# A change to a kernel

A Trainium2 kernel in Tile. Each change is traced through the code before it is run; then its result is given, and at the end why.

## The inputs

From the reference program:

~~~python
D_MODEL = 2048
BATCH = 1
SEQ = 512
DEPTH = 2
DEC_BATCH = 1
DEC_SEQ = 64
PAST_LEN = 128
CHUNK = 64
N_MIXERS = 2
N_A_LAYERS = (DEPTH + 1) // 2
N_B_LAYERS = DEPTH // 2
EPS = 1e-6
NEG_INF = -1e30
A_HEADS = 16
A_HEAD_DIM = D_MODEL // A_HEADS
A_WIDTH = A_HEADS * A_HEAD_DIM
A_LEFT_CHUNKS = 8
A_WINDOW = A_LEFT_CHUNKS * CHUNK
A_BAND = A_WINDOW + CHUNK
REL_CLIP = 128
A_SCALE = A_HEAD_DIM ** -0.5
B_HEADS = 16
B_NOPE = 128
B_ROPE = 64
B_V = 128
B_QK = B_NOPE + B_ROPE
B_Q_RANK = D_MODEL // 4
B_KV_RANK = 512
B_WIDTH = B_HEADS * B_V
B_IN = B_Q_RANK + B_KV_RANK + B_ROPE + B_WIDTH
B_SCALE = B_QK ** -0.5
ROPE_THETA = 10000.0
Q_BLOCK = 128
kernel_name = 'hybrid_chunkband_mla_streaming_step'
_drawn_inputs = setup_inputs
def setup_inputs(seed: int = 0) -> dict:
    key = jax.random.key(seed)
    ks = jax.random.split(key, 26)
    f32 = jnp.float32
    def nrm(k, shape, scale):
        return jax.random.normal(k, shape, f32) * scale
    def gain(k, shape):
        return 1.0 + 0.01 * jax.random.normal(k, shape, f32)
    a_cache = min(A_WINDOW, PAST_LEN)
    na, nb = N_A_LAYERS, N_B_LAYERS
    return {
        'x_prompt': nrm(ks[0], (BATCH, SEQ, D_MODEL), 1.0),
        'x_sample': nrm(ks[1], (DEC_BATCH, DEC_SEQ, D_MODEL), 1.0),
        'cache_a_k': nrm(ks[2], (na, DEC_BATCH, a_cache, A_HEADS, A_HEAD_DIM), 1.0),
        'cache_a_v': nrm(ks[3], (na, DEC_BATCH, a_cache, A_HEADS, A_HEAD_DIM), 1.0),
        'cache_b_ckv': nrm(ks[4], (nb, DEC_BATCH, PAST_LEN, B_KV_RANK), 1.0),
        'cache_b_krope': nrm(ks[5], (nb, DEC_BATCH, PAST_LEN, B_ROPE), 1.0),
        'a_ln': gain(ks[6], (na, D_MODEL)),
        'w_a_in': nrm(ks[7], (na, D_MODEL, 4 * A_WIDTH), D_MODEL ** -0.5),
        'a_q_norm': gain(ks[8], (na, A_HEAD_DIM)),
        'a_k_norm': gain(ks[9], (na, A_HEAD_DIM)),
        'a_rel_bias': nrm(ks[10], (na, A_HEADS, 2 * REL_CLIP + 1), 0.2),
        'w_a_out': nrm(ks[11], (na, A_WIDTH, D_MODEL), A_WIDTH ** -0.5),
        'b_ln': gain(ks[12], (nb, D_MODEL)),
        'w_b_in': nrm(ks[13], (nb, D_MODEL, B_IN), D_MODEL ** -0.5),
        'b_q_a_norm': gain(ks[14], (nb, B_Q_RANK)),
        'w_b_uq': nrm(ks[15], (nb, B_Q_RANK, B_HEADS * B_QK), B_Q_RANK ** -0.5),
        'b_kv_a_norm': gain(ks[16], (nb, B_KV_RANK)),
        'w_b_uk': nrm(ks[17], (nb, B_KV_RANK, B_HEADS * B_NOPE), B_KV_RANK ** -0.5),
        'w_b_uv': nrm(ks[18], (nb, B_KV_RANK, B_HEADS * B_V), B_KV_RANK ** -0.5),
        'b_q_nope_norm': gain(ks[19], (nb, B_NOPE)),
        'b_k_nope_norm': gain(ks[20], (nb, B_NOPE)),
        'b_q_rope_norm': gain(ks[21], (nb, B_ROPE)),
        'b_k_rope_norm': gain(ks[22], (nb, B_ROPE)),
        'w_b_out': nrm(ks[23], (nb, B_WIDTH, D_MODEL), B_WIDTH ** -0.5),
    }
def setup_inputs(seed=0):
    import zlib
    import numpy as np
    out = dict(_drawn_inputs(seed))
    spreads = {}
    factors = {'a_ln': 5.536,
     'a_q_norm': 8.0,
     'a_k_norm': 5.043,
     'a_rel_bias': 4.244,
     'b_ln': 5.72,
     'b_q_a_norm': 8.0,
     'b_kv_a_norm': 5.603,
     'b_q_nope_norm': 8.0,
     'b_k_nope_norm': 8.0,
     'b_q_rope_norm': 8.0,
     'b_k_rope_norm': 6.953,
     'cache_a_k': 8.0,
     'cache_a_v': 8.0}
    for name, (base, spread) in spreads.items():
        noise = np.random.default_rng([zlib.crc32(name.encode()), seed]).standard_normal(out[name].shape)
        drawn = base * np.exp(spread * noise) if base else spread * noise
        out[name] = __import__('jax').numpy.asarray(drawn.astype(out[name].dtype))
    for name, factor in factors.items():
        out[name] = (out[name] * factor).astype(out[name].dtype)
    return out
~~~

## The kernel

This version passes the check below.

~~~python
import numpy as np
import concourse.bass as bass
import concourse.tile as tile
from concourse import mybir
F32 = mybir.dt.float32
F32R = mybir.dt.float32r
AF = mybir.ActivationFunctionType
ALU = mybir.AluOpType
P = 128
D = 2048
KT = 16
NS = 64
NP = 512
N = NS + NP
NC = 128
NK = NC + N
PK = NC + NS
H = 16
EPS = 1e-6
BIG = 1e30
HUGE = 3e38
A_SCALE = 128 ** -0.5
B_SCALE = 192 ** -0.5
WH = 512
G_LNA, G_LNB, G_CQ, G_CKV, G_AQ, G_AK, G_QN, G_KN, G_QR, G_KR = 0, 16, 32, 36, 40, 41, 42, 43, 44, 45
N_G = 46
class Order:
    def __init__(self, slots):
        self.now = 0.0
        self.free = {t: [0.0] * n for t, n in slots.items()}
        self.streams = []
        self.count = 0
    def spawn(self, rank, gen):
        self.streams.append([rank, self.count, gen, 0.0])
        self.count += 1
        self.streams.sort(key=lambda s: s[:2])
    def ready_at(self, w):
        if w is None:
            return 0.0
        if isinstance(w, str):
            return min(self.free[w])
        if callable(w):
            return 0.0 if w() else None
        return w
    def run(self):
        while self.streams:
            at = [(self.ready_at(s[3]), s) for s in self.streams]
            at = [(t, s) for t, s in at if t is not None]
            assert at, "streams wait for each other"
            go = next((s for t, s in at if t <= self.now), None)
            if go is None:
                self.now = min(t for t, _ in at)
                continue
            try:
                go[3] = next(go[2])
            except StopIteration:
                self.streams.remove(go)
    def take(self, tag):
        f = self.free[tag]
        f[f.index(min(f))] = float("inf")
    def give(self, tag, after):
        f = self.free[tag]
        f[f.index(float("inf"))] = self.now + after
class Weights:
    def __init__(self, load, parts, ahead):
        self.load, self.parts, self.ahead = load, list(parts), ahead
        self.next, self.got = 0, []
    def prefetch(self, n):
        while len(self.got) < n and self.next < len(self.parts):
            self.got.append(self.load(*self.parts[self.next]))
            self.next += 1
    def get(self):
        self.prefetch(self.ahead + 1)
        return self.got.pop(0)
def build(tc, xT, wa_in, wa_out, wb_in, wuqk, wuqr, wuv, wb_out, kcT, vc, ckvcT, krcT, gains, rtab,
          ident, cosT, sinT, yT, kT, vT, ckvT, krT):
    nc = tc.nc
    nc.scalar.preload_act_table_set("natural_log_exp_and_others")
    with tc.manual_schedule(engines={mybir.EngineType.PE}):
        encoder(tc, xT, wa_in, wa_out, wb_in, wuqk, wuqr, wuv, wb_out, kcT, vc, ckvcT, krcT, gains, rtab,
                ident, cosT, sinT, yT, kT, vT, ckvT, krT)
def encoder(tc, xT, wa_in, wa_out, wb_in, wuqk, wuqr, wuv, wb_out, kcT, vc, ckvcT, krcT, gains, rtab,
            ident, cosT, sinT, yT, kT, vT, ckvT, krT):
    nc = tc.nc
    ACT = nc.scalar
    V = nc.vector
    od_ = Order({"mm": 2, "st": 1, "x": 2})
    def pool(name, bufs=1, side="left", space=None):
        kw = dict(name=name, bufs=bufs)
        if space is None:
            kw["side"] = side
            kw["reuse_waits"] = "tile"
        else:
            kw["space"] = space
        g = tc.tile_pool(**kw)
        return g, g.__enter__()
    def close(g):
        g.__exit__(None, None, None)
    g_d, dram = pool("dram", space=bass.MemoryType.DRAM)
    g_p, psum = pool("psum", space=bass.MemoryType.PSUM)
    g_c, cp = pool("const")
    g_w, wp = pool("weights")
    x1d = dram.tile([D, N], F32, name="x1d")
    od = dram.tile([D, N], F32, name="od")
    qrd = dram.tile([D, N], F32, name="qrd")
    def ps_of(tag, name):
        od_.take(tag)
        if tag == "x":
            return psum.tile([P, 512], F32, tag="x", bufs=2, name=name)
        return psum.tile([P, 2, 512], F32, tag=tag, bufs=2 if tag == "mm" else 1, name=name)
    def two(ap):
        return ap.rearrange("p (c n) -> p c n", c=2)
    def matmul(out, lhs, rhs, start, stop):
        n = rhs.shape[-1]
        if rhs.dtype == F32R:
            od_.now += (n / 2.4 + 3) / 1e3 if n >= 256 else 0.213
        else:
            od_.now += 4 * (max(n, 128) / 2.4 + 2) / 1e3
        nc.tensor.matmul(out, lhs, rhs, start=start, stop=stop)
    def transpose(out, in_):
        od_.now += 0.109
        nc.tensor.transpose(out=out, in_=in_, identity=idt)
    idt = cp.tile([P, P], F32, name="idt")
    gn = cp.tile([P, N_G], F32, name="gn")
    nc.gpsimd.dma_start(gn, gains)
    nc.gpsimd.dma_start(idt, ident)
    ones = cp.tile([P, P], F32R, name="ones")
    V.memset(ones.bitcast(F32), 1.0)
    blk = cp.tile([P, P], F32R, name="blk")
    V.memset(blk.bitcast(F32), 0.0)
    V.memset(blk[0:64, 0:64].bitcast(F32), 1.0)
    V.memset(blk[64:128, 64:128].bitcast(F32), 1.0)
    gs = cp.tile([P, 8], F32, name="gs")
    epst = cp.tile([P, 1], F32, name="epst")
    V.memset(epst, EPS)
    onet = cp.tile([P, 1], F32, name="onet")
    V.memset(onet, 1.0)
    def gain(col, to, factor):
        V.tensor_scalar_mul(gs[:, to:to + 1], gn[:, col:col + 1], factor)
        return gs[:, to:to + 1]
    gaq = gain(G_AQ, 0, A_SCALE / 256)
    gak = gain(G_AK, 1, -1.0 / 256)
    gqn = gain(G_QN, 2, B_SCALE / 256)
    gkn = gain(G_KN, 3, -1.0 / 256)
    gqr = gain(G_QR, 4, B_SCALE / 128)
    gkr = gain(G_KR, 5, -1.0 / 128)
    gkva = cp.tile([P, 4], F32, name="gkva")
    V.tensor_scalar_mul(gkva, gn[:, G_CKV:G_CKV + 4], -1.0 / 1024)
    def split(src, hi, lo):
        ACT.copy(hi, src)
        V.tensor_tensor(out=lo, in0=src, in1=hi.bitcast(F32), op=ALU.subtract)
    def split_g(src, col, hi, lo):
        ACT.activation(hi, src, AF.Identity, scale=col)
        V.scalar_tensor_tensor(out=lo, in0=src, scalar=col, in1=hi.bitcast(F32),
                               op0=ALU.mult, op1=ALU.subtract)
    def wload(src, name):
        raw = wp.tile([P, WH], F32, tag="wraw", bufs=3, name=name + "r")
        hi = wp.tile([P, WH], F32R, tag="whi", bufs=4, name=name + "h")
        lo = wp.tile([P, WH], F32R, tag="wlo", bufs=4, name=name + "l")
        nc.sync.dma_start(raw, src)
        split(raw, hi, lo)
        return hi, lo
    def parts_of(w2d, tiles, name, n=4):
        for m in tiles:
            for part in range(n):
                yield w2d[m * P:(m + 1) * P, part * WH:(part + 1) * WH], f"{name}{m}_{part}"
    def mm3(out, lhs, rhs, first, last):
        for j, (a, b) in enumerate(((0, 0), (0, 1), (1, 0))):
            for c in range(len(out)):
                matmul(out[c], lhs[a], rhs[c][b], start=first and j == 0, stop=last and j == 2)
    def proj(ps, ws, xs, width, nkt=KT, before=None):
        hh = width // 2
        for kt in range(nkt):
            if kt % 4 == 0:
                hi, lo = ws.get()
            if before is not None:
                yield from before(kt)
            s = slice(kt % 4 * P, kt % 4 * P + P)
            mm3([ps[:, c, :hh] for c in range(2)], (hi[:, s], lo[:, s]),
                [[x[:, c * hh:(c + 1) * hh] for x in xs[kt]] for c in range(2)], kt == 0, kt == nkt - 1)
            yield None
    def square_sum(acc, src, tp, w, first, name):
        if first:
            ACT.activation(acc, src, AF.Square)
            return
        sq = tp("sq", F32, name + "sq")[:, :w]
        ACT.activation(sq, src, AF.Square)
        V.tensor_tensor(out=acc, in0=acc, in1=sq, op=ALU.add)
    def col_sums(sq, tp, w, ones_ap, name, wait=2.0):
        sh = tp("sqh", F32R, name + "sh")[:, :w]
        sl = tp("sql", F32R, name + "sl")[:, :w]
        split(sq, sh, sl)
        h = w // 2
        yield od_.now + wait
        yield "st"
        st = ps_of("st", name + "st")
        for j, s in enumerate((sh, sl)):
            for c in range(2):
                matmul(st[:, c, :h], ones_ap, s[:, c * h:(c + 1) * h], start=j == 0, stop=j == 1)
        return st
    def squares(src, tp, w, ones_ap, name):
        sq = tp("sq", F32, name + "sq")[:, :w]
        ACT.activation(sq, src, AF.Square)
        return (yield from col_sums(sq, tp, w, ones_ap, name, L_SQ))
    def rnorm(st, n, tp, w, name, base=None, coef=None, xq=None):
        h = w // 2
        y = tp("y0", F32, name + "y")[:, :w]
        t = tp("t", F32, name + "t")[:, :w]
        plain = base is None and xq is None
        if plain:
            ACT.activation(two(y), st[:, :, :h], AF.Ln, scale=1.0 / n, bias=epst[:, 0:1])
        else:
            if base is None:
                V.tensor_scalar_add(two(xq), st[:, :, :h], n * EPS)
            else:
                xq = tp("sq", F32, name + "xq")[:, :w]
                V.scalar_tensor_tensor(out=two(xq), in0=two(base), scalar=coef, in1=st[:, :, :h],
                                       op0=ALU.mult, op1=ALU.add)
            ACT.activation(y, xq, AF.Ln, scale=1.0 / n)
        ACT.activation(y, y, AF.Exp, scale=-0.5)
        ACT.activation(t, y, AF.Square)
        if plain:
            V.scalar_tensor_tensor(out=two(t), in0=st[:, :, :h], scalar=n * EPS, in1=two(t),
                                   op0=ALU.add, op1=ALU.mult)
        else:
            V.tensor_tensor(out=t, in0=t, in1=xq, op=ALU.mult)
        od_.give("st", 5.0 if plain else 1.5)
        V.scalar_tensor_tensor(out=t, in0=t, scalar=3.0 * n, in1=y, op0=ALU.subtract, op1=ALU.mult)
        return t
    def scaled(raw, col, z):
        V.scalar_tensor_tensor(out=raw, in0=raw, scalar=col, in1=z, op0=ALU.mult, op1=ALU.mult)
    def raw_of(ps, tp, w, name):
        raw = tp("raw", F32, name)[:, :w]
        ACT.copy(two(raw), ps[:, :, :w // 2])
        od_.give("mm", 1.5)
        return raw
    def gate(ps, rs, dst, tp, name):
        V.tensor_tensor(out=two(dst), in0=ps[:, :, :288], in1=two(rs), op=ALU.mult)
        od_.give("mm", 1.5)
        u = tp("t", F32, name + "u")[:, :N]
        ACT.activation(u, dst, AF.Abs)
        ACT.activation(u, u, AF.Exp, scale=-1.0)
        ACT.activation(u, u, AF.Ln, bias=onet[:, 0:1])
        V.scalar_tensor_tensor(out=u, in0=dst, scalar=0.0, in1=u, op0=ALU.min, op1=ALU.subtract)
        ACT.activation(u, u, AF.Exp)
        V.tensor_tensor(out=dst, in0=dst, in1=u, op=ALU.mult)
    def softmax(s_ps, w, nb, pp, name):
        pr = pp.tile([P, 512], F32, tag="P", bufs=2, name=name + "P")[:, :w]
        sm = pp.tile([P, 4], F32, tag="sm", bufs=4, name=name + "sm")
        V.tensor_tensor_reduce(out=pr, in0=s_ps, in1=nb, op0=ALU.add, op1=ALU.min, scale=1.0,
                               scalar=HUGE, accum_out=sm[:, 0:1])
        od_.give("x", L_X)
        ACT.activation(pr, pr, AF.Exp, bias=sm[:, 0:1], scale=-1.0, accum_out=sm[:, 1:2])
        V.reciprocal(sm[:, 2:3], sm[:, 1:2])
        V.tensor_scalar_mul(pr, pr, sm[:, 2:3])
        return pr
    def attention(score, scored, nb, nbs, pt, vhl, vcache, vnew, sg, pp, name):
        pr, done = {}, {}
        def s_tile(i):
            yield "x"
            s = ps_of("x", f"{name}s{i}")
            if i < 0:
                score(s[:, :256], 0, 0, 256)
                pr[i] = softmax(s[:, :PK], PK, nbs, pp, name + "s")
            else:
                w = (i + 1) * P
                score(s[:, :max(w, 256)], NS + i * P, PK, max(w, 256))
                pr[i] = softmax(s[:, :w], w, nb[:, 512 - w:], pp, f"{name}{i}")
            done[i] = od_.now + L_SM
        def t_tile(i):
            yield done[i]
            yield "x"
            tps = ps_of("x", f"{name}t{i}")
            if i < 0:
                transpose(tps[:, :P], pr[i][:, :P])
                transpose(tps[:NS, P:2 * P], pr[i][:, P:PK])
                pts = pp.tile([P, 2 * P], F32, tag="pts", bufs=1, name=name + "pts")
                ACT.copy(pts[:, :P], tps[:, :P])
                V.tensor_copy(pts[:NS, P:], tps[:NS, P:2 * P])
                pr[i] = pts
            else:
                for kt in range(i + 1):
                    transpose(tps[:, kt * P:(kt + 1) * P], pr[i][:, kt * P:(kt + 1) * P])
                q0 = (i % 2) * P
                off = 2 if i < 2 else 0
                src = tps[:, :(i + 1) * P].rearrange("p (k q) -> p k q", q=P)
                hi, lo = (x[:, off:off + i + 1, q0:q0 + P] for x in pt)
                ACT.copy(hi, src)
                V.tensor_tensor(out=lo, in0=src, in1=hi.bitcast(F32), op=ALU.subtract)
            od_.give("x", L_T)
            done[i] = od_.now + L_T
        def o_tile(i):
            yield done[i]
            yield "x"
            o = ps_of("x", f"{name}o{i}")
            if i < 0:
                matmul(o[:, :P], vcache, pr[i][:, :P], start=True, stop=False)
                matmul(o[:, :P], vnew, pr[i][:NS, P:], start=False, stop=True)
                c, n = 0, NS
            else:
                nkt = i + 1
                off = 4 - nkt
                for kt in range(nkt):
                    mm3([o[:, :256]], [x(kt) for x in vhl], [[x[:, off + kt, :] for x in pt]],
                        kt == 0, kt == nkt - 1)
                c, n = NS + (i - 1) * P, 256
            V.tensor_tensor(out=sg[:, c:c + n], in0=sg[:, c:c + n], in1=o[:, :n], op=ALU.mult)
            od_.give("x", L_X)
        yield from s_tile(-1)
        yield from s_tile(0)
        yield from t_tile(-1)
        yield from s_tile(1)
        yield from t_tile(0)
        yield from o_tile(-1)
        yield from s_tile(2)
        yield from t_tile(1)
        yield from s_tile(3)
        scored()
        yield from o_tile(1)
        yield from t_tile(2)
        yield from t_tile(3)
        yield from o_tile(3)
    def make_pt(pp):
        pt = []
        for x in "hl":
            t = pp.tile([P, 4, 256], F32R, name="pt" + x)
            V.memset(t[:, 3, :P].bitcast(F32), 0.0)
            pt.append(t)
        return pt
    g_t1, t1 = pool("t1")
    g_o, op_ = pool("oa", side="right")
    g_at, ap_ = pool("atta", side="right")
    def tpa(tag, dt, name):
        return ap_.tile([P, N], dt, tag=tag, bufs=2 if tag in ("raw", "sq", "y0", "t") else 1, name=name)
    ws = Weights(wload, [p for hd in range(H) for w in range(4) for p in parts_of(wa_in, [w * H + hd], "wa")], 3)
    ws.prefetch(1)
    h, xs = [], []
    for kt in range(KT):
        x = op_.tile([P, N], F32, tag="o", bufs=16, name=f"x{kt}")
        xs.append(x)
        nc.sync.dma_start(x, xT[kt * P:(kt + 1) * P, :])
        hi = t1.tile([P, N], F32R, tag="hl", bufs=32, name=f"hh{kt}")
        lo = t1.tile([P, N], F32R, tag="hl", bufs=32, name=f"hl{kt}")
        split_g(x, gn[:, G_LNA + kt:G_LNA + kt + 1], hi, lo)
        h.append((hi, lo))
        if kt % 4 == 1:
            ws.prefetch(kt // 4 + 1)
    EX = ap_.tile([P, N], F32, name="EX")
    rs = ap_.tile([P, N], F32, name="rs")
    ptA = make_pt(ap_)
    nbA = []
    for i in range(2):
        t = ap_.tile([P, 512], F32, name=f"nbA{i}")
        V.memset(t[:, :256], 0.0)
        nbA.append(t)
    state = {"ln": False, "scored": -1, "in": False}
    o2 = [None] * H
    def stats_a():
        acc = tpa("acc", F32, "lna_acc")
        for kt in range(KT):
            square_sum(acc, xs[kt], tpa, N, kt == 0, f"lna{kt}")
        st = yield from col_sums(acc, tpa, N, ones, "lna", 20.0)
        z = rnorm(st, D, tpa, N, "lna", xq=EX)
        V.tensor_scalar_mul(rs, z, -0.5 / D)
        state["ln"] = True
    def head_a(hd):
        n_ = f"a{hd}"
        got = {}
        def qk_chain(which, ps):
            col = gak if which else gaq
            raw = raw_of(ps, tpa, N, f"{n_}raw{which}")
            if which:
                kc = ap_.tile([P, NC], F32, tag="kc", bufs=2, name=n_ + "kc")
                nc.sync.dma_start(kc, kcT[hd * P:(hd + 1) * P, :])
            yield lambda: state["ln"]
            st = yield from squares(raw, tpa, N, ones, f"{n_}{which}")
            z = rnorm(st, P, tpa, N, f"{n_}{which}", base=EX, coef=P * EPS / D)
            scaled(raw, col, z)
            yield lambda: state["scored"] >= hd - 1
            if which == 0:
                hi = ap_.tile([P, N], F32R, tag="qh", bufs=1, name=n_ + "qh")
                lo = ap_.tile([P, N], F32R, tag="ql", bufs=1, name=n_ + "ql")
                split(raw, hi, lo)
            else:
                nc.gpsimd.dma_start(kT[hd * P:(hd + 1) * P, :], raw)
                hi = ap_.tile([P, NK], F32R, tag="kh", bufs=1, name=n_ + "kh")
                lo = ap_.tile([P, NK], F32R, tag="kl", bufs=1, name=n_ + "kl")
                split(raw, hi[:, NC:], lo[:, NC:])
                split(kc, hi[:, :NC], lo[:, :NC])
            yield od_.now + L_RN
            got[which] = hi, lo
        def v_chain(ps):
            yield lambda: state["ln"]
            vt = tpa("raw", F32, n_ + "vt")
            V.tensor_tensor(out=two(vt), in0=ps[:, :, :288], in1=two(rs), op=ALU.mult)
            od_.give("mm", 1.5)
            nc.gpsimd.dma_start(vT[hd * P:(hd + 1) * P, :], vt)
            vs = ap_.tile([P, 2, P], F32, tag="vs", bufs=2, name=n_ + "vs")
            nc.sync.dma_start(vs[:, 0, :], vc[hd * P:(hd + 1) * P, :])
            yield od_.now + 2.0
            yield "x"
            tps = ps_of("x", n_ + "vts")
            transpose(tps[:NS, :P], vt[:, :NS])
            V.tensor_copy(vs[:NS, 1, :], tps[:NS, :P])
            od_.give("x", L_X)
            yield "x"
            tps = ps_of("x", n_ + "vtp")
            for i in range(4):
                transpose(tps[:, i * P:(i + 1) * P], vt[:, NS + i * P:NS + (i + 1) * P])
            vh = ap_.tile([P, 512], F32R, tag="vh", bufs=1, name=n_ + "vh")
            vl = ap_.tile([P, 512], F32R, tag="vl", bufs=1, name=n_ + "vl")
            split(tps, vh, vl)
            od_.give("x", L_T)
            got["v"] = vh, vl, vs
        def bias():
            T = ap_.tile([P, 256], F32, tag="T", bufs=2, name=n_ + "T")
            nc.sync.dma_start(T, rtab[hd * P:(hd + 1) * P, :])
            nb = nbA[hd % 2]
            nbs = ap_.tile([P, PK], F32, tag="nbs", bufs=1, name=n_ + "nbs")
            V.tensor_scalar(out=nb[:, 256:], in0=T, scalar1=T[:, 0:1], scalar2=-1.0,
                            op0=ALU.subtract, op1=ALU.mult)
            V.tensor_copy(nbs, nb[:, 256:256 + PK])
            V.memset(nb[0:64, 448:], BIG)
            return nb, nbs
        def attend():
            yield lambda: len(got) == 4
            (qh, ql), (kh, kl), (vh, vl, vs), sg = got[0], got[1], got["v"], got["g"]
            nb, nbs = bias()
            def score(out, q0, k0, n):
                mm3([out], (qh[:, q0:q0 + P], ql[:, q0:q0 + P]), [(kh[:, k0:k0 + n], kl[:, k0:k0 + n])],
                    True, True)
            def scored():
                state["scored"] = hd
            vhl = [lambda kt, t=t: t[:, kt * P:(kt + 1) * P] for t in (vh, vl)]
            yield from attention(score, scored, nb, nbs, ptA, vhl, vs[:, 0, :], vs[:NS, 1, :], sg, ap_, n_)
            oA[hd] = sg
        od_.spawn(0, attend())
        for which in (0, 1, 2, 3):
            yield "mm"
            ps = ps_of("mm", f"{n_}p{which}")
            yield from proj(ps, ws, h, N)
            if which < 2:
                od_.spawn(1, qk_chain(which, ps))
            elif which == 2:
                od_.spawn(1, v_chain(ps))
            else:
                yield lambda: state["ln"]
                sg = op_.tile([P, N], F32, tag="o", bufs=16, name=n_ + "sg")
                gate(ps, rs, sg, tpa, n_)
                got["g"] = sg
    oA = [None] * H
    def layer_a():
        for hd in range(H):
            yield from head_a(hd)
        state["in"] = True
    def heads_a(kt):
        for j in range(kt, min(kt + 3, H)):
            if o2[j] is None:
                if j > kt and oA[j] is None:
                    break
                yield lambda: oA[j] is not None
                hi = t1.tile([P, N], F32R, tag="hl", bufs=32, name=f"oh{j}")
                lo = t1.tile([P, N], F32R, tag="hl", bufs=32, name=f"ol{j}")
                split(oA[j], hi, lo)
                o2[j] = hi, lo
    wo = Weights(wload, parts_of(wa_out, range(KT), "wao"), 3)
    first = []
    def out_first_a():
        yield lambda: state["in"]
        for m in range(EARLY):
            yield "mm"
            ps = ps_of("mm", f"ao{m}")
            first.append(ps)
            yield from proj(ps, wo, o2, N, before=heads_a)
    od_.spawn(1, stats_a())
    od_.spawn(5, layer_a())
    od_.spawn(6, out_first_a())
    od_.run()
    close(g_at)
    close(g_o)
    g_x1, x1p = pool("x1", side="right")
    g_ao, aop = pool("aout", side="right")
    def tpo(tag, dt, name):
        return aop.tile([P, N], dt, tag=tag, bufs=2 if tag in ("xr", "x1", "sq") else 1, name=name)
    h = []
    acc = tpo("acc", F32, "lnb_acc")
    def out_a():
        for m in range(KT):
            xr = tpo("xr", F32, f"xr{m}")
            nc.sync.dma_start(xr, xT[m * P:(m + 1) * P, :])
            if m < EARLY:
                ps = first[m]
            else:
                yield "mm"
                ps = ps_of("mm", f"ao{m}")
                yield from proj(ps, wo, o2, N)
            x1 = tpo("x1", F32, f"x1_{m}")
            V.tensor_tensor(out=two(x1), in0=ps[:, :, :288], in1=two(xr), op=ALU.add)
            od_.give("mm", 1.5)
            nc.gpsimd.dma_start(x1d[m * P:(m + 1) * P, :], x1)
            hi = x1p.tile([P, N], F32R, tag="x1", bufs=32, name=f"bh{m}")
            lo = x1p.tile([P, N], F32R, tag="x1", bufs=32, name=f"bl{m}")
            split_g(x1, gn[:, G_LNB + m:G_LNB + m + 1], hi, lo)
            h.append((hi, lo))
            square_sum(acc, x1, tpo, N, m == 0, f"lnb{m}")
    od_.spawn(5, out_a())
    od_.run()
    close(g_t1)
    g_b, bp = pool("keepb")
    rs = bp.tile([P, N], F32, name="rsb")
    EC = bp.tile([P, N], F32, name="EC")
    cq = [(bp.tile([P, N], F32R, name=f"cqh{m}"), bp.tile([P, N], F32R, name=f"cql{m}")) for m in range(4)]
    ckv = [(bp.tile([P, NK], F32R, name=f"ckvh{m}"), bp.tile([P, NK], F32R, name=f"ckvl{m}")) for m in range(4)]
    KR = (bp.tile([P, NK], F32R, name="KRh"), bp.tile([P, NK], F32R, name="KRl"))
    sh_b, sl_b = (bp.tile([P, N], F32R, tag="sg", bufs=2, name=f"lnb_s{j}") for j in range(2))
    split(acc, sh_b, sl_b)
    close(g_ao)
    g_l, lp = pool("lat")
    def tpl(tag, dt, name):
        bufs = {"raw": 6, "sw": 1, "qrh": 1, "qrl": 1}.get(tag, 2)
        return lp.tile([P, N], dt, tag=tag, bufs=bufs, name=name)
    EX = lp.tile([P, N], F32, name="EXb")
    cos = lp.tile([P, N], F32, name="cos")
    sin = lp.tile([P, N], F32, name="sin")
    nc.gpsimd.dma_start(cos, cosT)
    nc.gpsimd.dma_start(sin, sinT)
    flag = {"ln": False, "cq": 0, "ec": False, "ckv": 0, "scored": -1, "gates": 0, "heads": 0, "rot": 0}
    gates, heads, vals = {}, {}, {}
    raws = []
    def stats_b():
        yield od_.now + 2.0
        yield "st"
        st = ps_of("st", "lnb_st")
        for j, s in enumerate((sh_b, sl_b)):
            for c in range(2):
                matmul(st[:, c, :288], ones, s[:, c * 288:(c + 1) * 288], start=j == 0, stop=j == 1)
        z = rnorm(st, D, tpl, N, "lnb", xq=EX)
        V.tensor_scalar_mul(rs, z, -0.5 / D)
        flag["ln"] = True
    def rope(x, name):
        sw = tpl("sw", F32, name + "sw")
        for j in range(4):
            i = j ^ 1
            nc.sync.dma_start(sw[j * 32:(j + 1) * 32, :], x[i * 32:(i + 1) * 32, :])
        V.tensor_tensor(out=x, in0=x, in1=cos, op=ALU.mult)
        V.tensor_tensor(out=sw, in0=sw, in1=sin, op=ALU.mult)
        V.tensor_tensor(out=x, in0=x, in1=sw, op=ALU.add)
    cq_acc = lp.tile([P, N], F32, name="cq_acc")
    ckv_acc = lp.tile([P, N], F32, name="ckv_acc")
    def q_latent(m, ps):
        raw = raw_of(ps, tpl, N, f"cqraw{m}")
        split_g(raw, gn[:, G_CQ + m:G_CQ + m + 1], *cq[m])
        square_sum(cq_acc, raw, tpl, N, m == 0, f"cq{m}")
        flag["cq"] += 1
        if m < 3:
            return
        yield lambda: flag["ln"]
        st = yield from col_sums(cq_acc, tpl, N, ones, "cq", 6.0)
        V.scalar_tensor_tensor(out=two(EC), in0=two(EX), scalar=512 * EPS / D, in1=st[:, :, :288],
                               op0=ALU.mult, op1=ALU.add)
        od_.give("st", 1.5)
        flag["ec"] = True
    def kv_latent(m, ps):
        raw = raw_of(ps, tpl, N, f"ckvraw{m}")
        raws.append(raw)
        square_sum(ckv_acc, raw, tpl, N, m == 0, f"ckv{m}")
        cc = lp.tile([P, NC], F32, tag="cc", bufs=1, name=f"cc{m}")
        nc.sync.dma_start(cc, ckvcT[m * P:(m + 1) * P, :])
        split(cc, ckv[m][0][:, :NC], ckv[m][1][:, :NC])
        if m < 3:
            return
        st = yield from col_sums(ckv_acc, tpl, N, ones, "ckv", 6.0)
        z = rnorm(st, 512, tpl, N, "ckv", base=EX, coef=512 * EPS / D)
        for j in range(4):
            scaled(raws[j], gkva[:, j:j + 1], z)
            nc.gpsimd.dma_start(ckvT[j * P:(j + 1) * P, :], raws[j])
            split(raws[j], ckv[j][0][:, NC:], ckv[j][1][:, NC:])
    def rotary_key(ps):
        raw = raw_of(ps, tpl, N, "krraw")
        st = yield from squares(raw, tpl, N, blk, "kr")
        scaled(raw, gkr, rnorm(st, 64, tpl, N, "kr", base=EX, coef=64 * EPS / D))
        rope(raw, "kr")
        nc.gpsimd.dma_start(krT, raw[:64, :])
        split(raw, KR[0][:, NC:], KR[1][:, NC:])
        cc = lp.tile([P, NC], F32, tag="cc", bufs=1, name="krc")
        nc.sync.dma_start(cc, krcT)
        split(cc, KR[0][:, :NC], KR[1][:, :NC])
    def gate_of(hd, ps, tp):
        yield lambda: flag["ln"]
        sg = bp.tile([P, N], F32, tag="sg", bufs=2, name=f"g{hd}sg")
        gate(ps, rs, sg, tp, f"g{hd}")
        gates[hd] = sg
    def latents():
        ws = Weights(wload, [p for m in (0, 1, 2, 3, 4, 5, 6, 7, 8, 9, 10) for p in parts_of(wb_in, [m], "wb")], 2)
        for m in range(11):
            yield "mm"
            ps = ps_of("mm", f"lat{m}")
            yield from proj(ps, ws, h, N)
            od_.spawn(1, q_latent(m, ps) if m < 4 else kv_latent(m - 4, ps) if m < 8 else rotary_key(ps)
                      if m == 8 else gate_of(m - 9, ps, tpl))
    def rotary_queries():
        wr = Weights(wload, parts_of(wuqr, range(8), "wr", 1), 1)
        yield lambda: flag["ec"]
        for pr in range(8):
            yield "mm"
            ps = ps_of("mm", f"r{pr}")
            yield from proj(ps, wr, cq, N, 4)
            od_.spawn(1, rotary_chain(pr, ps))
            yield lambda: flag["rot"] >= pr
    def rotary_chain(pr, ps):
        n_ = f"r{pr}"
        raw = raw_of(ps, tpl, N, n_ + "raw")
        st = yield from squares(raw, tpl, N, blk, n_)
        scaled(raw, gqr, rnorm(st, 64, tpl, N, n_, base=EC, coef=64 * EPS / 512))
        flag["rot"] += 1
        rope(raw, n_)
        hi = tpl("qrh", F32R, n_ + "hi")
        lo = tpl("qrl", F32R, n_ + "lo")
        split(raw, hi, lo)
        for j in range(2):
            a = slice(j * 64, j * 64 + 64)
            r0 = (2 * pr + j) * P
            nc.sync.dma_start(qrd[r0:r0 + 64, :], hi[a, :].bitcast(F32))
            nc.sync.dma_start(qrd[r0 + 64:r0 + 128, :], lo[a, :].bitcast(F32))
    od_.spawn(0, stats_b())
    od_.spawn(5, latents())
    od_.spawn(3, rotary_queries())
    od_.run()
    close(g_l)
    g_h, hp = pool("headsb")
    def tph(tag, dt, name):
        return hp.tile([P, NK], dt, tag=tag, bufs=2 if tag == "raw" else 1, name=name)
    mask = hp.tile([P, 512], F32, name="mask")
    V.memset(mask, 0.0)
    V.memset(mask[0:64, 448:], BIG)
    ptB = make_pt(hp)
    o2 = [None] * H
    def gates_b():
        ws = Weights(wload, parts_of(wb_in, range(11, 25), "wb"), 1)
        for hd in range(2, H):
            yield lambda: flag["heads"] >= hd - 1
            yield "mm"
            ps = ps_of("mm", f"g{hd}")
            yield from proj(ps, ws, h, N)
            od_.spawn(2, gate_of(hd, ps, tph))
        flag["gates"] = 1
    def prepare():
        order = []
        for hd in range(H):
            if hd % 2 == 0:
                order += [(wuv[hd // 2 * P:(hd // 2 + 1) * P, j * WH:(j + 1) * WH], f"wv{hd}_{j}") for j in range(2)]
            order += [(wuqk[hd * P:(hd + 1) * P, j * WH:(j + 1) * WH], f"wqk{hd}_{j}") for j in range(2)]
        ws = Weights(wload, order, 1)
        for hd in range(H):
            if hd % 2 == 0:
                yield from values(hd // 2, ws)
            yield lambda: flag["scored"] >= hd - 2
            yield "mm"
            ps = ps_of("mm", f"b{hd}q")
            yield from proj(ps, ws, cq, N, 4)
            od_.spawn(1, qk_chain(hd, 0, ps))
            yield "mm"
            ps = ps_of("mm", f"b{hd}k")
            yield from proj(ps, ws, ckv, NK, 4)
            od_.spawn(1, qk_chain(hd, 1, ps))
    def values(pr, ws):
        n_ = f"v{pr}"
        w = [ws.get(), ws.get()]
        yield lambda: flag["heads"] >= 2 * pr
        VH = hp.tile([P, 4, 256], F32R, tag="VH", bufs=1, name=n_ + "VH")
        VL = hp.tile([P, 4, 256], F32R, tag="VL", bufs=1, name=n_ + "VL")
        VS = hp.tile([P, 2, 256], F32, tag="VS", bufs=1, name=n_ + "VS")
        for blkset in ((0, 128), (192, 320, 448, 576)):
            yield "mm"
            ps = ps_of("mm", f"{n_}v{len(blkset)}")
            pv = ps.rearrange("p a (b n) -> p (a b) n", n=256)
            for j, t0 in enumerate(blkset):
                for kt in range(4):
                    mm3([pv[:, j, :]], [x[:, t0:t0 + P] for x in ckv[kt]],
                        [[x[:, kt % 2 * 256:(kt % 2 + 1) * 256] for x in w[kt // 2]]], kt == 0, kt == 3)
                    yield None
            if len(blkset) == 2:
                ACT.copy(VS[:, 0, :], pv[:, 0, :])
                V.tensor_copy(VS[:NS, 1, :], pv[:NS, 1, :])
            else:
                split(pv, VH, VL)
            od_.give("mm", 2.0)
        vals[pr] = VH, VL, VS
    got = {}
    def qk_chain(hd, which, ps):
        n_ = f"b{hd}{'qk'[which]}"
        w = NK if which else N
        raw = raw_of(ps, tph, w, n_ + "raw")
        st = yield from squares(raw, tph, w, ones, n_)
        z = rnorm(st, P, tph, w, n_, base=None if which else EC, coef=P * EPS / 512)
        scaled(raw, gkn if which else gqn, z)
        yield lambda: flag["scored"] >= hd - 1
        hi = hp.tile([P, w], F32R, tag="qk"[which] + "h", bufs=1, name=n_ + "h")
        lo = hp.tile([P, w], F32R, tag="qk"[which] + "l", bufs=1, name=n_ + "l")
        split(raw, hi, lo)
        if not which:
            qr = hp.tile([P, N], F32R, tag="QR", bufs=1, name=n_ + "QR")
            nc.gpsimd.dma_start(qr, qrd[hd * P:(hd + 1) * P, :])
            got[hd, "r"] = qr
        yield od_.now + L_RN
        got[hd, which] = hi, lo
    def attend_all():
        for hd in range(H):
            yield lambda: (hd, 0) in got and (hd, 1) in got and hd in gates and hd // 2 in vals
            yield from attend(hd)
            flag["heads"] = hd + 1
    def attend(hd):
        n_ = f"b{hd}"
        (qh, ql), (kh, kl), qr = got[hd, 0], got[hd, 1], got[hd, "r"]
        VH, VL, VS = vals[hd // 2]
        sg = gates[hd]
        def score(out, q0, k0, n):
            mm3([out], (qh[:, q0:q0 + P], ql[:, q0:q0 + P]), [(kh[:, k0:k0 + n], kl[:, k0:k0 + n])], True, False)
            matmul(out, qr[:, q0:q0 + P], KR[0][:, k0:k0 + n], start=False, stop=False)
            matmul(out, qr[:, q0:q0 + P], KR[1][:, k0:k0 + n], start=False, stop=True)
        def scored():
            flag["scored"] = hd
        c0 = (hd % 2) * P
        vhl = [lambda kt, t=t: t[:, kt, c0:c0 + P] for t in (VH, VL)]
        yield from attention(score, scored, mask, mask[:, :PK], ptB, vhl, VS[:, 0, c0:c0 + P],
                             VS[:NS, 1, c0:c0 + P], sg, hp, n_)
        if hd < H - DIRECT:
            nc.gpsimd.dma_start(od[hd * P:(hd + 1) * P, :], sg)
        else:
            yield lambda: flag["gates"]
            out_split(hd, sg)
    def out_split(kt, o):
        hi = x1p.tile([P, N], F32R, tag="x1", bufs=32, name=f"boh{kt}")
        lo = x1p.tile([P, N], F32R, tag="x1", bufs=32, name=f"bol{kt}")
        split(o, hi, lo)
        o2[kt] = hi, lo
    def reload(kt):
        o = tph("raw", F32, f"bo{kt}")[:, :N]
        nc.sync.dma_start(o, od[kt * P:(kt + 1) * P, :])
        out_split(kt, o)
    def heads_in(kt):
        for j in range(kt, min(kt + 3, H - DIRECT)):
            if o2[j] is None:
                if j > kt and flag["heads"] <= j:
                    break
                yield lambda: flag["heads"] > j
                reload(j)
        yield lambda: o2[kt] is not None
    wo = Weights(wload, parts_of(wb_out, range(KT), "wbo"), 3)
    first = []
    def out_first():
        yield lambda: flag["gates"]
        for m in range(EARLY):
            yield "mm"
            ps = ps_of("mm", f"bo{m}")
            first.append(ps)
            yield from proj(ps, wo, o2, N, before=heads_in)
    od_.spawn(0, attend_all())
    od_.spawn(3, prepare())
    od_.spawn(5, gates_b())
    od_.spawn(6, out_first())
    od_.run()
    close(g_h)
    close(g_b)
    g_bo, bo = pool("bout")
    def out_b():
        for m in range(KT):
            xr = bo.tile([P, N], F32, tag="xr", bufs=2, name=f"bxr{m}")
            nc.sync.dma_start(xr, x1d[m * P:(m + 1) * P, :])
            if m < EARLY:
                ps = first[m]
            else:
                yield "mm"
                ps = ps_of("mm", f"bo{m}")
                yield from proj(ps, wo, o2, N)
            y = bo.tile([P, N], F32, tag="y", bufs=2, name=f"by{m}")
            V.tensor_tensor(out=two(y), in0=ps[:, :, :288], in1=two(xr), op=ALU.add)
            od_.give("mm", 1.5)
            nc.gpsimd.dma_start(yT[m * P:(m + 1) * P, :], y)
    od_.spawn(5, out_b())
    od_.run()
    close(g_bo)
    close(g_x1)
    for g in (g_w, g_c, g_p, g_d):
        close(g)
DIRECT, EARLY = 2, 2
L_SQ, L_RN, L_X, L_SM, L_T = 4.0, 6.0, 1.5, 3.0, 2.0
_OUTS = [("yT", (D, N)), ("kT", (D, N)), ("vT", (D, N)), ("ckvT", (512, N)), ("krT", (64, N))]
def lay_out(x_prompt, x_sample, cache_a_k, cache_a_v, cache_b_ckv, cache_b_krope, a_ln, w_a_in, a_q_norm, a_k_norm,
            a_rel_bias, w_a_out, b_ln, w_b_in, b_q_a_norm, w_b_uq, b_kv_a_norm, w_b_uk, w_b_uv, b_q_nope_norm,
            b_k_nope_norm, b_q_rope_norm, b_k_rope_norm, w_b_out):
    c = np.ascontiguousarray
    def tiles(w, width=P):
        k, m = w.shape
        return c(np.asarray(w).reshape(k // P, P, m // width, width).transpose(2, 1, 0, 3).reshape(
            m // width * P, k // P * width))
    f = {}
    f["xT"] = c(np.concatenate([np.asarray(x_sample)[0].T, np.asarray(x_prompt)[0].T], axis=1))
    f["wa_in"] = tiles(w_a_in[0])
    f["wa_out"] = tiles(w_a_out[0])
    wb = np.asarray(w_b_in)[0]
    f["wb_in"] = tiles(np.concatenate([wb[:, :1024], wb[:, 1024:1088], wb[:, 1024:1088], wb[:, 1088:]], axis=1))
    uq = np.asarray(w_b_uq)[0].reshape(512, H, 192)
    qn = tiles(uq[:, :, :128].reshape(512, D))
    f["wuqk"] = c(np.concatenate([qn, tiles(w_b_uk[0])], axis=1))
    f["wuqr"] = tiles(uq[:, :, 128:].reshape(512, H * 64))
    f["wuv"] = tiles(w_b_uv[0], 256)
    f["wb_out"] = tiles(w_b_out[0])
    f["kcT"] = c(np.asarray(cache_a_k)[0, 0].transpose(1, 2, 0).reshape(D, NC))
    f["vc"] = c(np.asarray(cache_a_v)[0, 0].transpose(1, 0, 2).reshape(H * NC, P))
    f["ckvcT"] = c(np.asarray(cache_b_ckv)[0, 0].T)
    f["krcT"] = c(np.tile(np.asarray(cache_b_krope)[0, 0].T, (2, 1)))
    def cols(v):
        return np.asarray(v)[0].reshape(-1, P).T
    def twice(v):
        return np.tile(np.asarray(v)[0], 2)[:, None]
    f["gains"] = c(np.concatenate([cols(a_ln), cols(b_ln), cols(b_q_a_norm), cols(b_kv_a_norm), cols(a_q_norm),
                                   cols(a_k_norm), cols(b_q_nope_norm), cols(b_k_nope_norm), twice(b_q_rope_norm),
                                   twice(b_k_rope_norm)], axis=1))
    tab = np.asarray(a_rel_bias)[0]
    far = np.clip(P + np.arange(P)[:, None] - np.arange(2 * P)[None, :], -P, P) + P
    f["rtab"] = c(tab[:, far].reshape(H * P, 2 * P))
    f["ident"] = np.eye(P, dtype=np.float32)
    pos = np.concatenate([NC + np.arange(NS), np.arange(NP)]).astype(np.float32)
    inv = (10000.0 ** (-np.arange(32, dtype=np.float64) / 32)).astype(np.float32)
    ang = (pos[None, :] * inv[:, None]).astype(np.float64)
    co, si = np.cos(ang).astype(np.float32), np.sin(ang).astype(np.float32)
    f["cosT"] = c(np.concatenate([co] * 4, axis=0))
    f["sinT"] = c(np.concatenate([-si, si, -si, si], axis=0))
    return f
def kernel(**inputs):
    import concourse.bacc as bacc
    from concourse.bass_utils import run_bass_kernel_spmd
    nc = bacc.Bacc("TRN2", target_bir_lowering=False, num_devices=1)
    arrays = lay_out(**inputs)
    args = {k: nc.dram_tensor(k, a.shape, F32, kind="ExternalInput").ap() for k, a in arrays.items()}
    for k, s in _OUTS:
        args[k] = nc.dram_tensor(k, s, F32, kind="ExternalOutput").ap()
    with tile.TileContext(nc) as tc:
        build(tc, **args)
    r = run_bass_kernel_spmd(nc, [arrays], core_ids=[0]).results[0]
    def tok(a):
        return np.ascontiguousarray(a[:, :NS].T)[None], np.ascontiguousarray(a[:, NS:].T)[None]
    ys, yp = tok(r["yT"])
    ks, kp = tok(r["kT"])
    vs, vp = tok(r["vT"])
    cs, cp = tok(r["ckvT"])
    rs, rp = tok(r["krT"])
    def heads(a):
        return a.reshape(1, 1, a.shape[1], H, P)
    return yp, ys, heads(kp), heads(vp), cp[None], rp[None], heads(ks), heads(vs), cs[None], rs[None]
~~~

## The check

Each version is built for the chip and then run in the instruction-level simulator with its race detector on. The run must end, and the outputs must be finite and agree with the reference within bounds. A version can fail by a data race, a semaphore race, a deadlock, NaN or inf, wrong values, a read of memory that it has not written, or a refusal by the build. The simulator fills memory that was never written with NaN and refuses most reads of bytes that still belong to an earlier tile. Tile gives a tile its slot at its first write; tiles of one tag take their slots in the order in which the code first writes them, while other ready work may be reordered; a deadlock over slots is found when the kernel is built.

## Change 1, to the kernel above

~~~diff
--- before.py
+++ after.py
@@ -69,8 +69,8 @@
         while len(self.got) < n and self.next < len(self.parts):
             self.got.append(self.load(*self.parts[self.next]))
             self.next += 1
-    def get(self):
-        self.prefetch(self.ahead + 1)
+    def get(self, ahead=None):
+        self.prefetch((self.ahead if ahead is None else ahead) + 1)
         return self.got.pop(0)
 def build(tc, xT, wa_in, wa_out, wb_in, wuqk, wuqr, wuv, wb_out, kcT, vc, ckvcT, krcT, gains, rtab,
           ident, cosT, sinT, yT, kT, vT, ckvT, krT):
@@ -254,7 +254,7 @@
         V.reciprocal(sm[:, 2:3], sm[:, 1:2])
         V.tensor_scalar_mul(pr, pr, sm[:, 2:3])
         return pr
-    def attention(score, scored, nb, nbs, pt, vhl, vcache, vnew, sg, pp, name):
+    def attention(score, scored, nb, nbs, pt, late, pp, name):
         pr, done = {}, {}
         def s_tile(i):
             yield "x"
@@ -291,6 +291,8 @@
             done[i] = od_.now + L_T
         def o_tile(i):
             yield done[i]
+            yield lambda: late() is not None
+            vhl, vcache, vnew, sg = late()
             yield "x"
             o = ps_of("x", f"{name}o{i}")
             if i < 0:
@@ -423,17 +425,22 @@
             V.memset(nb[0:64, 448:], BIG)
             return nb, nbs
         def attend():
-            yield lambda: len(got) == 4
-            (qh, ql), (kh, kl), (vh, vl, vs), sg = got[0], got[1], got["v"], got["g"]
+            yield lambda: 0 in got and 1 in got
+            (qh, ql), (kh, kl) = got[0], got[1]
             nb, nbs = bias()
             def score(out, q0, k0, n):
                 mm3([out], (qh[:, q0:q0 + P], ql[:, q0:q0 + P]), [(kh[:, k0:k0 + n], kl[:, k0:k0 + n])],
                     True, True)
             def scored():
                 state["scored"] = hd
-            vhl = [lambda kt, t=t: t[:, kt * P:(kt + 1) * P] for t in (vh, vl)]
-            yield from attention(score, scored, nb, nbs, ptA, vhl, vs[:, 0, :], vs[:NS, 1, :], sg, ap_, n_)
-            oA[hd] = sg
+            def late():
+                if "v" not in got or "g" not in got:
+                    return None
+                vh, vl, vs = got["v"]
+                return ([lambda kt, t=t: t[:, kt * P:(kt + 1) * P] for t in (vh, vl)],
+                        vs[:, 0, :], vs[:NS, 1, :], got["g"])
+            yield from attention(score, scored, nb, nbs, ptA, late, ap_, n_)
+            oA[hd] = got["g"]
         od_.spawn(0, attend())
         for which in (0, 1, 2, 3):
             yield "mm"
@@ -524,7 +531,7 @@
     sin = lp.tile([P, N], F32, name="sin")
     nc.gpsimd.dma_start(cos, cosT)
     nc.gpsimd.dma_start(sin, sinT)
-    flag = {"ln": False, "cq": 0, "ec": False, "ckv": 0, "scored": -1, "gates": 0, "heads": 0, "rot": 0}
+    flag = {"ln": False, "cq": 0, "ec": False, "ckv": 0, "scored": -1, "gates": 0, "heads": 0, "rot": 0, "prepared": 0}
     gates, heads, vals = {}, {}, {}
     raws = []
     def stats_b():
@@ -638,22 +645,21 @@
     def gates_b():
         ws = Weights(wload, parts_of(wb_in, range(11, 25), "wb"), 1)
         for hd in range(2, H):
-            yield lambda: flag["heads"] >= hd - 1
+            yield lambda: flag["heads"] >= hd - GA
             yield "mm"
             ps = ps_of("mm", f"g{hd}")
             yield from proj(ps, ws, h, N)
+            yield lambda: flag["heads"] >= hd - 1
             od_.spawn(2, gate_of(hd, ps, tph))
         flag["gates"] = 1
     def prepare():
         order = []
         for hd in range(H):
+            order += parts_of(wuqk, [hd], "wqk", 2)
             if hd % 2 == 0:
-                order += [(wuv[hd // 2 * P:(hd // 2 + 1) * P, j * WH:(j + 1) * WH], f"wv{hd}_{j}") for j in range(2)]
-            order += [(wuqk[hd * P:(hd + 1) * P, j * WH:(j + 1) * WH], f"wqk{hd}_{j}") for j in range(2)]
+                order += parts_of(wuv, [hd // 2], "wv", 2)
         ws = Weights(wload, order, 1)
         for hd in range(H):
-            if hd % 2 == 0:
-                yield from values(hd // 2, ws)
             yield lambda: flag["scored"] >= hd - 2
             yield "mm"
             ps = ps_of("mm", f"b{hd}q")
@@ -663,10 +669,11 @@
             ps = ps_of("mm", f"b{hd}k")
             yield from proj(ps, ws, ckv, NK, 4)
             od_.spawn(1, qk_chain(hd, 1, ps))
-    def values(pr, ws):
+            if hd % 2 == 0:
+                yield lambda: flag["heads"] >= hd
+                yield from values_of(hd // 2, [ws.get(), ws.get(0)])
+    def values_of(pr, w):
         n_ = f"v{pr}"
-        w = [ws.get(), ws.get()]
-        yield lambda: flag["heads"] >= 2 * pr
         VH = hp.tile([P, 4, 256], F32R, tag="VH", bufs=1, name=n_ + "VH")
         VL = hp.tile([P, 4, 256], F32R, tag="VL", bufs=1, name=n_ + "VL")
         VS = hp.tile([P, 2, 256], F32, tag="VS", bufs=1, name=n_ + "VS")
@@ -702,28 +709,32 @@
             qr = hp.tile([P, N], F32R, tag="QR", bufs=1, name=n_ + "QR")
             nc.gpsimd.dma_start(qr, qrd[hd * P:(hd + 1) * P, :])
             got[hd, "r"] = qr
+        flag["prepared"] += 1
         yield od_.now + L_RN
         got[hd, which] = hi, lo
     def attend_all():
         for hd in range(H):
-            yield lambda: (hd, 0) in got and (hd, 1) in got and hd in gates and hd // 2 in vals
+            yield lambda: (hd, 0) in got and (hd, 1) in got
             yield from attend(hd)
             flag["heads"] = hd + 1
     def attend(hd):
         n_ = f"b{hd}"
         (qh, ql), (kh, kl), qr = got[hd, 0], got[hd, 1], got[hd, "r"]
-        VH, VL, VS = vals[hd // 2]
-        sg = gates[hd]
         def score(out, q0, k0, n):
             mm3([out], (qh[:, q0:q0 + P], ql[:, q0:q0 + P]), [(kh[:, k0:k0 + n], kl[:, k0:k0 + n])], True, False)
             matmul(out, qr[:, q0:q0 + P], KR[0][:, k0:k0 + n], start=False, stop=False)
             matmul(out, qr[:, q0:q0 + P], KR[1][:, k0:k0 + n], start=False, stop=True)
         def scored():
             flag["scored"] = hd
-        c0 = (hd % 2) * P
-        vhl = [lambda kt, t=t: t[:, kt, c0:c0 + P] for t in (VH, VL)]
-        yield from attention(score, scored, mask, mask[:, :PK], ptB, vhl, VS[:, 0, c0:c0 + P],
-                             VS[:NS, 1, c0:c0 + P], sg, hp, n_)
+        def late():
+            if hd // 2 not in vals or hd not in gates:
+                return None
+            VH, VL, VS = vals[hd // 2]
+            c0 = (hd % 2) * P
+            return ([lambda kt, t=t: t[:, kt, c0:c0 + P] for t in (VH, VL)], VS[:, 0, c0:c0 + P],
+                    VS[:NS, 1, c0:c0 + P], gates[hd])
+        yield from attention(score, scored, mask, mask[:, :PK], ptB, late, hp, n_)
+        sg = gates[hd]
         if hd < H - DIRECT:
             nc.gpsimd.dma_start(od[hd * P:(hd + 1) * P, :], sg)
         else:
@@ -749,7 +760,7 @@
     wo = Weights(wload, parts_of(wb_out, range(KT), "wbo"), 3)
     first = []
     def out_first():
-        yield lambda: flag["gates"]
+        yield lambda: flag["gates"] and flag["prepared"] == 2 * H
         for m in range(EARLY):
             yield "mm"
             ps = ps_of("mm", f"bo{m}")
@@ -783,7 +794,7 @@
     close(g_x1)
     for g in (g_w, g_c, g_p, g_d):
         close(g)
-DIRECT, EARLY = 2, 2
+DIRECT, EARLY, GA = 2, 2, 2
 L_SQ, L_RN, L_X, L_SM, L_T = 4.0, 6.0, 1.5, 3.0, 2.0
 _OUTS = [("yT", (D, N)), ("kT", (D, N)), ("vT", (D, N)), ("ckvT", (512, N)), ("krT", (64, N))]
 def lay_out(x_prompt, x_sample, cache_a_k, cache_a_v, cache_b_ckv, cache_b_krope, a_ln, w_a_in, a_q_norm, a_k_norm,
~~~

### Trace

1. Hunks in diff order.
 - `Weights.get` takes an optional `ahead`.
 - `attention` takes `late` in place of `vhl, vcache, vnew, sg`.
 - `o_tile` waits for `late()` before it takes an "x" bank.
 - Layer A `attend` starts on q and k alone.
 - `flag` gains "prepared".
 - `gates_b` starts its projection at `heads >= hd - GA` and waits for `hd - 1` before it spawns the gate, holding an "mm" slot meanwhile.
 - `prepare` reorders the weights (wqk, then wv on even heads) and runs the values after q and k.
 - `values_of` takes its weights as an argument.
 - `qk_chain` counts "prepared"; `attend_all` and `attend` use `late`.
 - `out_first` also waits for `prepared == 2 * H`; `GA = 2` is added.

2. Names and shapes. `parts_of(wuqk, [hd], "wqk", 2)` slices rows hd*128 and columns 0:512 and 512:1024; `wuqk` is 2048 x 1024. `wuv` is `tiles(.., 256)`: 8*128 rows, 4*256 columns, so two parts cover it. `order += generator` extends a list. The old `values` had one caller, which is replaced. `ready_at` calls a callable, so `yield lambda: late() is not None` works. `vals`, `gates` and `got` are filled by `values_of`, `gate_of` and the chains before `late` returns a tuple.

3. Weight order against consumption. Head 0: q gets wqk0_0, k gets wqk0_1, values get wv0_0 and wv0_1. Head 1: wqk1_0, wqk1_1. Head 2: wqk2, then wv1. Head 15 is odd and ends on wqk15_1. Each `proj` with nkt=4 makes one get, so the list and its use agree.

4. Do the four `whi`/`wlo` slots suffice? After k's get, `got` holds wv_0. `ws.get()` loads wv_1 and pops wv_0; `ws.get(0)` has prefetch(1) already met and pops wv_1, loading nothing. So `prepare` keeps two unconsumed tiles during the values. `gates_b` keeps at most its current tile and one ahead. At the next q get, the wv matmuls have been issued, and two new tiles plus the gates' two make four. Without the `get(0)` a fifth would be live; with it the sum stays at four.

5. `out_first` uses `wo` with ahead 3, four tiles. It waits for `flag["gates"]` (all gate projections issued, list used up) and `prepared == 32`. Sixteen heads with two chains each add one apiece, so 32 is reached, after the last projection. Nothing else then needs weight slots. The `raw` tag used by `reload` is also free, since the count is raised after `split(raw, hi, lo)`.

6. Can the gate's held "mm" slot stall everything? For hd=2, `heads >= 0` holds at once; the projection fills one slot and waits for heads >= 1. That needs attend(0): q0, k0, values 0 and gate 0. `prepare` takes one "mm" at a time: q's `raw_of` gives it back as its chain starts, k's likewise, and each `blkset` gives after its copy. One slot is enough. Middle, hd=8: held until heads >= 7, so attend(6), which needs gates[6] (spawned at heads >= 5) and vals[3], whose wait is heads >= 6. Last, hd=15: started at heads 13, spawned at 14, then gates=1; attend(14) waits for that flag after its own attention, and does not feed it. No circle.

7. Does PSUM slot reuse work out of order, with one slot held and the other cycling? Tile allocates from a free pool, and `Order.take` marks only the slot that is free. Every `give` follows the reading instruction, so a new PSUM tile waits only for instructions already issued.

8. `prepare` waits. Values for even hd wait `heads >= hd`, that is attend(hd-1), which needs vals of the earlier pair and its q and k, issued before, and gates[hd-1], which waits for no later head count than `heads >= hd-2`. Then attend(hd) gets `late`, and only then sets scored=hd. q(hd+1) waits scored >= hd-1, already met. VH, VL and VS (bufs=1) are written after heads >= 2*pr, so all old o_tiles are issued.

9. `raw` has two slots in layer B. q(hd) and k(hd) hold both until scored >= hd-1; q(hd+1) waits for the same value in a stream of rank 3, behind the rank-1 chains. If scored came early, q(hd+1)'s copy follows q(hd)'s by two 4-tile projections, about 6 us, against `L_SQ` of 4. Gate slots: g2 reuses g0's `sg` after heads >= 1, with the `od` store issued.

10. Layer A: may attend(hd+1) now overlap attend(hd) on the shared `ptA`? qk_chain(hd+1) waits `scored >= hd`, then `yield od_.now + L_RN`, so it starts no sooner than T+6, T being the moment of scored(hd). Remaining for hd: o1 at about T+1, t2 at T+1.7, t3 at `done[3]` = T+3, o3 at about T+5.6. The first write of ptA by hd+1 is t(0), after s(-1), s(0), then t(-1), which waits done[-1] = s(-1)+3, so T+9 or later. attend(hd) also comes first by spawn count at equal rank. A v_chain that takes "x" costs about 2 us, which leaves margin. This order rests on the clock of `Order`, which is deterministic, and not on a flag.

11. Tag "P" (2 slots): s(-1) of hd+1 is issued after t2 and t3 of hd, by the same times. `nbs` and `pts` are rewritten after their earlier readers; `nbA` alternates. Within a head, while o(-1) waits, only pr[1] is unread in tag "P" and no "x" slot is held, so v_chain can take its banks.

12. Layer A `vh`/`vl` (bufs=1): v_chain(hd+1) comes after three projections of about 12 us each past gate hd. attend(hd) then has only o(-1) to o3 left, less than formerly, so the reuse is no tighter. `raw` for vt(hd) needs scored(hd-1), which does not depend on v(hd).

13. Weighing. New waits, counts and operand shapes close. The riskiest new access is the write of `ptA` by t(0) of head hd+1 beside o(3) of hd, closed by `yield od_.now + L_RN` after `state["scored"] >= hd - 1` and by stream order; a misjudged slot cycle comes next. The forecast is a pass.

Verdict before the run: it passes the check (chance of passing: 86 in 100).

### Result

The version passed the check.

## Why change 1 passed

A near version deadlocked:

~~~text
DeadlockException: Deadlock detected!
Tile b3qQR_16582 (needed by I-16583, InstDMACopy from kernel.py::707) is waiting for a slot of tag 'QR' of pool 'headsb' (bufs=1); all of that tag's slots are held by b2qQR_16257.
Tile wv1_1h_16367 (needed by I-16370, InstTensorCopy from kernel.py::150) is waiting for a slot of tag 'whi' of pool 'weights' (bufs=4); all of that tag's slots are held by wb12_1h_16180, wb12_2h_16322, wqk3_1h_16265, wv1_0h_16361.
Tile wqk4_1r_16665 (needed by I-16668, InstDMACopy from kernel.py::160) is waiting for a slot of tag 'wraw' of pool 'weights' (bufs=3); all of that tag's slots are held by wb12_3r_16536, wqk4_0r_16554, wv1_1r_16366.
[cut]
~~~

From that version to this one (the hunks that bear on the fault; 3 others are left out):

~~~diff
--- before.py
+++ after.py
@@ -70,6 +70,6 @@
             self.got.append(self.load(*self.parts[self.next]))
             self.next += 1
-    def get(self):
-        self.prefetch(self.ahead + 1)
+    def get(self, ahead=None):
+        self.prefetch((self.ahead if ahead is None else ahead) + 1)
         return self.got.pop(0)
 def build(tc, xT, wa_in, wa_out, wb_in, wuqk, wuqr, wuv, wb_out, kcT, vc, ckvcT, krcT, gains, rtab,
@@ -654,5 +654,10 @@
         flag["gates"] = 1
     def prepare():
-        ws = Weights(wload, parts_of(wuqk, range(H), "wqk", 2), 1)
+        order = []
+        for hd in range(H):
+            order += parts_of(wuqk, [hd], "wqk", 2)
+            if hd % 2 == 0:
+                order += parts_of(wuv, [hd // 2], "wv", 2)
+        ws = Weights(wload, order, 1)
         for hd in range(H):
             yield lambda: flag["scored"] >= hd - 2
@@ -665,9 +670,7 @@
             yield from proj(ps, ws, ckv, NK, 4)
             od_.spawn(1, qk_chain(hd, 1, ps))
-    def values():
-        ws = Weights(wload, parts_of(wuv, range(8), "wv", 2), 0)
-        for pr in range(8):
-            yield lambda: flag["heads"] >= 2 * pr
-            yield from values_of(pr, [ws.get(), ws.get()])
+            if hd % 2 == 0:
+                yield lambda: flag["heads"] >= hd
+                yield from values_of(hd // 2, [ws.get(), ws.get(0)])
     def values_of(pr, w):
         n_ = f"v{pr}"
@@ -764,5 +768,4 @@
             yield from proj(ps, wo, o2, N, before=heads_in)
     od_.spawn(0, attend_all())
-    od_.spawn(2, values())
     od_.spawn(3, prepare())
     od_.spawn(5, gates_b())
~~~

The riskiest place is the four-slot `whi`/`wlo` tags in layer B. `gates_b` can hold its current tile and one ahead, so two tiles for `prepare` fill the four slots. It now draws `wqk` and `wv` from one list, and `[ws.get(), ws.get(0)]` pops the second `wv` tile without loading the next `wqk`. Two plus two is four.

The near version gave the values their own stream beside `wqk`, spawned at rank 2. Its message shows the excess. `whi` is full with `wb12_1h`, `wb12_2h`, `wqk3_1h` and `wv1_0h`, and `wv1_1h` is a fifth. `wv1_0h` stays until the last value block, which also needs `wv1_1h`. `wqk3_1h` was prefetched for head 3's key projection, and the `wb12` tiles belong to a gate projection that had begun. PE keeps the written order under `manual_schedule`, so likely those matmuls stand behind the values' matmuls and free nothing. The `QR` and `wraw` waits are likely consequences.

The deciding rule is that tiles live together in one tag may not outnumber its `bufs` when the release lies behind the waiter. The count comes from the code and the full slots from the message. The kernel before change 1 already shared one list for `wv` and `wqk`.

On a chip. No chip run of this version is shown, and a pass in the simulator leaves that open.

The trace in hindsight. Step 4 decided it: it counted two tiles for `prepare`, two for `gates_b`, and named `get(0)` as what keeps a fifth away. The message lists exactly four holders and a fifth waiting, from another arrangement of the streams. The version with plain `get()` there was not run. The kernel before change 1 took both `wv` tiles with plain `get()`, which also loads the next `wqk` tile, and it passed; so a fifth tile by count does not alone make a deadlock, and step 4 did not ask whether its slot is released by matmuls written before its own.



Recounted: the value weights have 8*128 rows, a layer A projection takes about 11.8 us, and query then key in layer B about 6.5 us. Step 13 ranked `ptA` above the slot cycle; the pass settles both for the simulator. Step 10 rests on the estimated clock of `Order`, which is printed. No step rested on left-out lines.

To carry over. When streams that share a weight tag are split, merged or reordered, count each stream's current and prefetched tiles at the point where they overlap, and compare the sum with `bufs`. Check that each release does not lie behind the waiting consumer in the written PE order.
